# A change to a kernel

A Trainium2 kernel in Tile. Each change is traced through the code before it is run; then its result is given, and at the end why.

## The inputs

From the reference program:

~~~python
D_MODEL = 2048
BATCH = 1
SEQ = 256
DEPTH = 1
PLE_DIM = 256
ATTN_HEADS = 8
ATTN_HEAD_DIM = 128
ATTN_BLOCK = 128
MLSTM_HEADS = 4
MLSTM_QK_DIM = 128
MLSTM_V_DIM = 256
MLSTM_CHUNK = 64
CONV_WIDTH = 4
ATTN_WIDTH = ATTN_HEADS * ATTN_HEAD_DIM
MLSTM_QK_WIDTH = MLSTM_HEADS * MLSTM_QK_DIM
MLSTM_WIDTH = MLSTM_HEADS * MLSTM_V_DIM
MIX_WIDTH = ATTN_WIDTH + MLSTM_WIDTH
D_FF = -(-8 * D_MODEL // (3 * 256)) * 256
IN_WIDTHS = (ATTN_WIDTH, ATTN_WIDTH, ATTN_WIDTH, ATTN_HEADS,
             MLSTM_QK_WIDTH, MLSTM_QK_WIDTH, MLSTM_WIDTH, MLSTM_HEADS, MLSTM_HEADS, MLSTM_WIDTH)
IN_COLS = sum(IN_WIDTHS)
EPS = 1e-6
kernel_name = 'fox_mlstm_parallel_hybrid_block'
_first_inputs = setup_inputs
_narrow_inputs = setup_inputs
~~~

The reference program's inputs, by name, type and shape:

~~~text
x: float32 [1, 256, 2048]
p: float32 [1, 1, 256, 256]
w_norm_mix: float32 [1, 2048]
w_in: float32 [1, 2048, 6160]
fox_f_bias: float32 [1, 8]
q_norm_w: float32 [1, 128]
k_norm_w: float32 [1, 128]
mlstm_conv_w: float32 [1, 4, 1024]
mlstm_conv_b: float32 [1, 1024]
mlstm_i_bias: float32 [1, 4]
mlstm_f_bias: float32 [1, 4]
mlstm_out_norm_w: float32 [1, 1024]
w_out: float32 [1, 2048, 2048]
w_norm_ffn: float32 [1, 2048]
w_ffn_gate: float32 [1, 2048, 5632]
w_ffn_up: float32 [1, 2048, 5632]
w_ffn_down: float32 [1, 5632, 2048]
w_norm_ple: float32 [1, 2048]
w_ple_gate: float32 [1, 2048, 2048]
w_ple_proj: float32 [1, 256, 2048]
w_ple_post_norm: float32 [1, 2048]
~~~

## The kernel

This version passes the check below.

~~~python
from contextlib import ExitStack, contextmanager
import concourse.bass as bass
import concourse.tile as tile
from concourse import mybir
from concourse.masks import make_identity
F32 = mybir.dt.float32
F32R = mybir.dt.float32r
BF16 = mybir.dt.bfloat16
I32 = mybir.dt.int32
AF = mybir.ActivationFunctionType
ALU = mybir.AluOpType
AX = mybir.AxisListType
P = 128
EPS = 1e-6
NEG = -1e30
def block_kernel(ctx, tc, x, p, w_norm_mix, w_in, fox_f_bias, q_norm_w, k_norm_w, conv_w, conv_b,
                 i_bias, f_bias, out_norm_w, w_out, w_norm_ffn, w_gate, w_up, w_down, w_norm_ple,
                 w_ple_gate, w_ple_proj, w_ple_post, out):
    nc = tc.nc
    x, p, out = x[0], p[0, 0], out[0]
    w_in, w_out, w_gate, w_up, w_down = w_in[0], w_out[0], w_gate[0], w_up[0], w_down[0]
    w_ple_gate, w_ple_proj = w_ple_gate[0], w_ple_proj[0]
    D = x.shape[1]
    DFF = w_gate.shape[1]
    KD = D // P
    const = ctx.enter_context(tc.tile_pool(name="const", bufs=1))
    res = ctx.enter_context(tc.tile_pool(name="res", bufs=1))
    act = ctx.enter_context(tc.tile_pool(name="act", bufs=8))
    wpool = ctx.enter_context(tc.tile_pool(name="wpool", bufs=4))
    quads = ctx.enter_context(tc.tile_pool(name="quads", bufs=2))
    small = ctx.enter_context(tc.tile_pool(name="small", bufs=2))
    ps = ctx.enter_context(tc.tile_pool(name="ps", bufs=2, space=bass.MemoryType.PSUM))
    ident = const.tile([P, P], F32, name="ident")
    make_identity(nc, ident)
    rows_a = const.tile([16, P], F32, name="rows_a")
    nc.sync.dma_start(out=rows_a, in_=w_norm_mix[0].rearrange("(a c) -> a c", c=P))
    warm = const.tile([P, 1], F32, name="warm")
    nc.vector.memset(warm, 0.0)
    nc.scalar.activation(warm, warm, AF.Copy)
    xres = res.tile([P, 2, D], F32, name="xres")
    x_v = x.rearrange("(b p) k -> p b k", p=P)
    def load_x(c0, c1):
        nc.sync.dma_start(out=xres[:, :, c0:c1], in_=x_v[:, :, c0:c1])
    rows_b = const.tile([82, P], F32, name="rows_b")
    def load_rows_b():
        r0 = 0
        for src in (w_norm_ffn[0], w_norm_ple[0], out_norm_w[0], conv_w[0].rearrange("t c -> (t c)"), conv_b[0],
                    q_norm_w[0], k_norm_w[0]):
            nr = src.shape[0] // P
            nc.sync.dma_start(out=rows_b[r0:r0 + nr, :], in_=src.rearrange("(a c) -> a c", c=P))
            r0 += nr
        for c0, src in ((0, fox_f_bias[0]), (8, f_bias[0]), (12, i_bias[0])):
            nc.sync.dma_start(out=gb[:, c0:c0 + src.shape[0]], in_=src.partition_broadcast(P))
    gb = const.tile([P, 16], F32, name="gb")
    vec_a = const.tile([P, 16], F32, name="vec_a")
    vec_b = const.tile([P, 82], F32, name="vec_b")
    def load_vec(rows, vec, n):
        t = ps.tile([P, 512], F32, name="tr")
        nc.tensor.transpose(t[:, 0:n], rows, ident[0:n, 0:n])
        nc.vector.tensor_copy(vec, t[:, 0:n])
    v_ffn, v_ple, v_on, v_cw, v_cb = 0, 16, 32, 40, 72
    v_q, v_k = 80, 81
    @contextmanager
    def in_order(engines):
        traced = nc.cur_bb.bb.instructions
        start = len(traced)
        yield
        last = {}
        for ins in list(traced[start:]):
            if ins.engine in engines:
                if ins.engine in last:
                    tc.add_manual_dep(ins, last[ins.engine].name,
                                      mybir.DependencyInfo(mybir.DependencyClass.NoSync, mybir.DependencyReason.DATA),
                                      reason="in_order")
                last[ins.engine] = ins
    def rsqrt(y, ss, scale, shape):
        v = small.tile(shape, F32, name="rs_v")
        t = small.tile(shape, F32, name="rs_t")
        nc.vector.tensor_scalar(v, ss, scale, EPS, ALU.mult, ALU.add)
        nc.vector.tensor_scalar(t.bitcast(I32), v.bitcast(I32), 1, None, ALU.logical_shift_right)
        nc.vector.tensor_scalar(y.bitcast(I32), t.bitcast(I32), -1, 0x5f3759df, ALU.mult, ALU.add)
        for _ in range(3):
            nc.vector.tensor_tensor(t, y, y, op=ALU.mult)
            nc.vector.scalar_tensor_tensor(t, v, -0.5, t, op0=ALU.mult, op1=ALU.mult)
            nc.vector.scalar_tensor_tensor(y, t, 1.5, y, op0=ALU.add, op1=ALU.mult)
    def sumsq(dst, src):
        sq = small.tile([P, 512], BF16, name="sq")
        n = src.shape[-1]
        nc.scalar.activation(sq[:, 0:n], src, AF.Square, accum_out=dst)
    def new_act():
        return (act.tile([P, 4, 256], F32R, name="act_h"), act.tile([P, 4, 256], F32R, name="act_l"))
    def split(dst, k, nk, src, scale=None):
        hi, lo = dst[0][:, k:k + nk, :], dst[1][:, k:k + nk, :]
        if scale is None:
            nc.scalar.copy(hi, src)
            nc.vector.tensor_tensor(lo, src, hi.bitcast(F32), op=ALU.subtract)
        else:
            nc.scalar.activation(hi, src, AF.Copy, scale=scale)
            nc.vector.scalar_tensor_tensor(lo, src, scale, hi.bitcast(F32), op0=ALU.mult, op1=ALU.subtract)
    bg = []
    class Task:
        def __init__(self, steps, after=()):
            self.steps, self.after, self.done = steps, after, False
            bg.append(self)
        def step(self):
            if next(self.steps, bg) is bg:
                self.done = True
                bg.remove(self)
    def advance(count):
        for t in [t for t in bg if all(a.done for a in t.after)][:count]:
            t.step()
    made_by = {}
    def transpose_pair(srcs):
        t = ps.tile([P, 2, 256], F32, name="tr")
        for j in range(2):
            for b in range(2):
                nc.tensor.transpose(t[:, j, b * P:(b + 1) * P], srcs(b, j), ident)
        return t
    def transpose_in(dst, srcs, k0, scales):
        n = len(scales)
        for j0 in range(0, n, 2):
            if j0:
                yield
            t = transpose_pair(lambda b, j: srcs(b, j0 + j))
            if scales[j0] is None:
                split(dst, k0 + j0, 2, t)
            else:
                for j in range(2):
                    split(dst, k0 + j0 + j, 1, t[:, j:j + 1, :], scales[j0 + j])
    def block_transpose(dst, srcs):
        for b in range(2):
            src = srcs(b).rearrange("p (k c) -> p k c", c=P)
            for i in range(4):
                yield
                for j in range(4):
                    nc.vector.transpose(dst[32 * j:32 * j + 32, :, b * P + 32 * i:b * P + 32 * i + 32],
                                        src[32 * i:32 * i + 32, :, 32 * j:32 * j + 32])
    def scratch():
        return quads.tile([P, 4, 256], F32, name="quad")
    def split_by_blocks(dst, tmp, srcs, scales):
        yield from block_transpose(tmp, srcs)
        for k in range(0, 4, 2):
            yield
            if scales[k] is None:
                split(dst, k, 2, tmp[:, k:k + 2, :])
            else:
                for j in (k, k + 1):
                    split(dst, j, 1, tmp[:, j:j + 1, :], scales[j])
    def linear(w, acts, c0, n, pieces=None, before=None, load=None, width=2):
        po = [ps.tile([P, 512], F32, name=f"acc{b}") for b in range(2)]
        total = w.shape[0] // P
        if pieces is None:
            step = 1024 // n if n < 512 else 2
            pieces = [(k, min(step, total - k)) for k in range(0, total, step)]
        count = 0
        for kt, nk in pieces:
            if before is None:
                advance(width)
            def piece(name, dt):
                return wpool.tile([P, 1024], dt, name=name)[:, 0:nk * n].rearrange("p (k n) -> p k n", k=nk)
            if load is not None:
                load(kt)
            wr = piece("wr", F32)
            nc.sync.dma_start(out=wr, in_=w[kt * P:(kt + nk) * P, c0:c0 + n].rearrange("(k p) n -> p k n", p=P))
            wh, wl = piece("wh", F32R), piece("wl", F32R)
            nc.scalar.copy(wh, wr)
            nc.vector.tensor_tensor(wl, wr, wh.bitcast(F32), op=ALU.subtract)
            if before is not None:
                before(kt, nk)
            for j in range(nk):
                ah, al = acts[(kt + j) // 4]
                while id(ah) in made_by and not made_by[id(ah)].done:
                    advance(2)
                kk = (kt + j) % 4
                count += 1
                for b in range(2):
                    s = slice(b * P, (b + 1) * P)
                    nc.tensor.matmul(po[b][:, 0:n], ah[:, kk, s], wh[:, j, :], start=count == 1, stop=False)
                    nc.tensor.matmul(po[b][:, 0:n], ah[:, kk, s], wl[:, j, :], start=False, stop=False)
                    nc.tensor.matmul(po[b][:, 0:n], al[:, kk, s], wh[:, j, :], start=False, stop=count == total)
        return [t[:, 0:n] for t in po]
    with tc.tile_pool(name="mixp", bufs=1) as mp:
        acts_x = [new_act() for _ in range(4)]
        qs_w = const.tile([P, 1], F32, name="qs_w")
        ss_x = const.tile([P, 2, 4], F32, name="ss_x")
        rstd1 = const.tile([P, 2], F32, name="rstd1")
        x_cols = {0: 0, 1: 256, **{k: 256 + k * 128 for k in range(2, KD - 2, 2)}}
        def x_cols_at(kt):
            if kt in x_cols:
                load_x(x_cols[kt], x_cols[kt] + 256)
        x_pairs = iter(range(0, KD, 2))
        def x_pair():
            k = next(x_pairs, None)
            if k is not None:
                for _ in transpose_in(acts_x[k // 4], lambda b, j: xres[:, b, (k + j) * P:(k + j + 1) * P], k % 4,
                                      [vec_a[:, k + j:k + j + 1] for j in range(2)]):
                    pass
        def x_piece(kt, nk):
            if kt != 1:
                x_pair()
        def x_stats():
            for c in range(4):
                for b in range(2):
                    sumsq(ss_x[:, b, c:c + 1], xres[:, b, c * 512:(c + 1) * 512])
            ssr = small.tile([P, 2], F32, name="ssr")
            nc.vector.tensor_reduce(ssr, ss_x, axis=AX.X, op=ALU.add)
            rsqrt(rstd1, ssr, 1.0 / D, [P, 2])
        tasks = {}
        def params():
            load_rows_b()
            yield
            yield
            load_vec(rows_b, vec_b, 82)
            nc.vector.tensor_scalar(qs_w, vec_b[:, v_q:v_q + 1], float(P) ** -0.5, None, ALU.mult)
        def quad(name, bufs):
            return mp.tile([P, 4, 256], F32, name=name, bufs=bufs)
        def qk_norm(s, dT, vec):
            ss = small.tile([P, 2, 4], F32, name="ss_qk")
            rr = small.tile([P, 2, 4], F32, name="r_qk")
            for b in range(2):
                for h in range(4):
                    sumsq(ss[:, b, h:h + 1], s[:, b, h * P:(h + 1) * P])
                yield
            rsqrt(rr, ss, 1.0 / P, [P, 2, 4])
            for b in range(2):
                yield
                sv = s[:, b, :].rearrange("p (h d) -> p h d", d=P)
                nc.vector.tensor_tensor(sv, sv, rr[:, b, :].unsqueeze(2).broadcast_to([P, 4, P]), op=ALU.mult)
            for k in range(0, 4, 2):
                yield
                t = transpose_pair(lambda b, j: s[:, b, (k + j) * P:(k + j + 1) * P])
                nc.scalar.activation(dT[:, k:k + 2, :], t, AF.Copy, scale=vec)
        def qk_proj(c0, which, before=None):
            first = [(0, 1), (1, 1)] + [(k, 2) for k in range(2, KD, 2)]
            if before is None:
                po = linear(w_in, acts_x, c0, 512)
            else:
                with in_order((mybir.EngineType.Activation, mybir.EngineType.DVE)):
                    load_vec(rows_a, vec_a, 16)
                    po = linear(w_in, acts_x, c0, 512, before=before, load=x_cols_at, pieces=first)
                    x_stats()
                tasks["params"] = Task(params())
            s = quad("qs", 2).rearrange("p (b k) t -> p b (k t)", b=2)
            for b in range(2):
                nc.scalar.activation(s[:, b, :], po[b], AF.Copy, scale=rstd1[:, b:b + 1])
            dT = quad("qkT", 4)
            return dT, Task(qk_norm(s, dT, qs_w if which == "q" else vec_b[:, v_k:v_k + 1]), [tasks["params"]])
        q0 = qk_proj(0, "q", x_piece)
        k0 = qk_proj(1024, "k")
        sA = mp.tile([P, 2, 1032], F32, name="m8", bufs=3)
        sB = mp.tile([P, 2, 1032], F32, name="sB")
        for c in range(3):
            po = linear(w_in, acts_x, 3072 + c * 344, 344)
            for b in range(2):
                nc.scalar.activation(sA[:, b, c * 344:(c + 1) * 344], po[b], AF.Copy, scale=rstd1[:, b:b + 1])
        u = mp.tile([P, 8, 259], F32, name="m8", bufs=3)
        cv = mp.tile([P, 8, 256], F32, name="m8", bufs=3)
        nc.gpsimd.memset(u[:, :, 0:3], 0.0)
        def conv(j0):
            t = transpose_pair(lambda b, j: sA[:, b, 8 + (j0 + j) * P:8 + (j0 + j + 1) * P])
            nc.scalar.copy(u[:, j0:j0 + 2, 3:259], t)
            for ch in (j0, j0 + 1):
                for tap in range(4):
                    yield
                    if tap == 0:
                        nc.vector.tensor_scalar(cv[:, ch, :], u[:, ch, 0:256], vec_b[:, v_cw + ch:v_cw + ch + 1],
                                                vec_b[:, v_cb + ch:v_cb + ch + 1], ALU.mult, ALU.add)
                    else:
                        k = v_cw + tap * 8 + ch
                        nc.vector.scalar_tensor_tensor(cv[:, ch, :], u[:, ch, tap:tap + 256], vec_b[:, k:k + 1],
                                                       cv[:, ch, :], op0=ALU.mult, op1=ALU.add)
            yield
            nc.scalar.activation(u[:, j0:j0 + 2, 0:256], cv[:, j0:j0 + 2, :], AF.Sigmoid)
            yield
            nc.vector.scalar_tensor_tensor(cv[:, j0:j0 + 2, :], u[:, j0:j0 + 2, 0:256],
                                           float(P) ** -0.5 if j0 < 4 else 1.0, cv[:, j0:j0 + 2, :],
                                           op0=ALU.mult, op1=ALU.mult)
        convs = [Task(conv(j0), [tasks["params"]]) for j0 in range(0, 8, 2)]
        for c in range(3):
            po = linear(w_in, acts_x, 4104 + c * 344, 344)
            for b in range(2):
                nc.scalar.activation(sB[:, b, c * 344:(c + 1) * 344], po[b], AF.Copy, scale=rstd1[:, b:b + 1])
        ones = mp.tile([P, P], F32, name="ones")
        Ut = mp.tile([P, P], F32, name="Ut")
        Uc = mp.tile([P, P], F32, name="Uc")
        Un = mp.tile([P, P], F32, name="Un")
        Ch = mp.tile([P, P], F32, name="Ch")
        sel = mp.tile([44, 12], F32R, name="sel")
        identb = mp.tile([P, P], BF16, name="identb")
        maskb = mp.tile([P, P], BF16, name="maskb")
        nc.gpsimd.memset(ones, 1.0)
        nc.gpsimd.affine_select(out=Ut, in_=ones, compare_op=ALU.is_ge, fill=0.0, base=0, pattern=[[1, P]],
                                channel_multiplier=-1)
        nc.gpsimd.memset(Ch, -1.0)
        nc.gpsimd.affine_select(out=Ch, in_=Ch, compare_op=ALU.is_ge, fill=0.0, base=63, pattern=[[0, P]],
                                channel_multiplier=-1)
        nc.gpsimd.tensor_tensor(out=Uc, in0=Ut, in1=Ch, op=ALU.add)
        nc.gpsimd.tensor_tensor(out=Un, in0=Ut, in1=ones, op=ALU.subtract)
        nc.gpsimd.memset(maskb, 0.0)
        nc.gpsimd.affine_select(out=maskb, in_=maskb, compare_op=ALU.is_ge, fill=NEG, base=0, pattern=[[-1, P]],
                                channel_multiplier=1)
        make_identity(nc, identb)
        sel0 = mp.tile([44, 12], F32, name="sel0")
        nc.gpsimd.memset(sel0, 0.0)
        for base in (0, -32):
            nc.gpsimd.affine_select(out=sel0, in_=sel0, compare_op=ALU.not_equal, fill=1.0, base=base,
                                    pattern=[[-1, 12]], channel_multiplier=1)
        nc.gpsimd.tensor_copy(sel, sel0)
        z, iz, za, zs, zt, nl = (mp.tile([P, 2, 12], F32, name=n) for n in ("z", "iz", "za", "zs", "zt", "nl"))
        R = mp.tile([44, 384], F32R, name="R")
        ncT = mp.tile([P, 2, 4], F32, name="ncT")
        nBT = mp.tile([P, 2, 4], F32, name="nBT")
        nc.gpsimd.memset(iz, 0.0)
        nc.gpsimd.memset(R.bitcast(F32), 0.0)
        def gates():
            for b in range(2):
                nc.vector.tensor_tensor(z[:, b, 0:8], sA[:, b, 0:8], gb[:, 0:8], op=ALU.add)
                nc.vector.tensor_tensor(z[:, b, 8:12], sB[:, b, 1028:1032], gb[:, 8:12], op=ALU.add)
                nc.vector.tensor_tensor(iz[:, b, 8:12], sB[:, b, 1024:1028], gb[:, 12:16], op=ALU.add)
            nc.vector.scalar_tensor_tensor(za, z, -1.0, z, op0=ALU.mult, op1=ALU.max)
            nc.scalar.activation(za, za, AF.Exp, scale=-1.0)
            yield
            nc.vector.tensor_scalar(zt, za, 2.0, None, ALU.add)
            nc.vector.reciprocal(zt, zt)
            nc.vector.tensor_tensor(zs, za, zt, op=ALU.mult)
            nc.vector.tensor_tensor(za, zs, zs, op=ALU.mult)
            nc.vector.tensor_scalar(zt, za, 1.0 / 15, None, ALU.mult)
            yield
            for d in (13, 11, 9, 7, 5, 3):
                nc.vector.scalar_tensor_tensor(zt, zt, 1.0 / d, za, op0=ALU.add, op1=ALU.mult)
            nc.vector.scalar_tensor_tensor(zs, zt, 1.0, zs, op0=ALU.add, op1=ALU.mult)
            nc.vector.tensor_scalar(zt, z, -1.0, 0.0, ALU.mult, ALU.max)
            nc.vector.scalar_tensor_tensor(nl, zs, 2.0, zt, op0=ALU.mult, op1=ALU.add)
            yield
            pr = ps.tile([P, 512], F32, name="tr")
            for c0, terms in ((0, ((nl, 0, Uc), (iz, 0, ident))),
                              (128, ((nl, 0, Un), (nl, 1, Ch), (iz, 0, ident))),
                              (256, ((nl, 1, Uc), (iz, 1, ident)))):
                for i, (a, b, m) in enumerate(terms):
                    nc.tensor.matmul(pr[0:12, c0:c0 + P], a[:, b, :], m, start=i == 0, stop=i == len(terms) - 1)
            nc.scalar.copy(R[0:12, :], pr[0:12, 0:384])
            nc.vector.tensor_tensor(R[32:44, :], pr[0:12, 0:384], R[0:12, :].bitcast(F32), op=ALU.subtract)
            yield
            pt = ps.tile([P, 512], F32, name="tr")
            for b in range(2):
                nc.tensor.matmul(pt[:, b * 4:b * 4 + 4], Uc, nl[:, b, 8:12], start=True, stop=True)
            nc.tensor.matmul(pt[:, 8:12], Ut, nl[:, 0, 8:12], start=True, stop=True)
            nc.tensor.matmul(pt[:, 12:16], ones, nl[:, 0, 8:12], start=True, stop=False)
            nc.tensor.matmul(pt[:, 12:16], Ut, nl[:, 1, 8:12], start=False, stop=True)
            nc.vector.tensor_copy(ncT, pt[:, 0:8].rearrange("p (b h) -> p b h", b=2))
            nc.vector.tensor_copy(nBT, pt[:, 8:16].rearrange("p (b h) -> p b h", b=2))
        gates_done = Task(gates())
        NK = (P, 2 * P)
        def bias_mms(t, b, h, start):
            r0 = 0 if b == 0 else 128
            nc.tensor.matmul(t[:, b, 0:NK[b]], sel[:, h:h + 1].broadcast_to([44, P]), R[:, r0:r0 + NK[b]], start=start, stop=False)
            nc.tensor.matmul(t[:, b, b * P:(b + 1) * P], identb, maskb, start=False, stop=True)
        def transpose_probs(src):
            t = ps.tile([P, 512], F32, name="tr")
            nc.tensor.transpose(t[:, 0:128], src[:, 0, 0:P], ident)
            nc.tensor.transpose(t[:, 128:256], src[:, 1, 0:P], ident)
            nc.tensor.transpose(t[:, 256:384], src[:, 1, P:2 * P], ident)
            d = mp.tile([P, 384], F32, name="probT", bufs=2)
            nc.scalar.copy(d, t[:, 0:384])
            return d
        ssh = mp.tile([P, 2, 4], F32, name="ssh")
        rh = mp.tile([P, 2, 4], F32, name="rh")
        def mlstm(h):
            pD = ps.tile([P, 2, 256], F32, name="sc")
            for b in range(2):
                bias_mms(pD, b, 8 + h, True)
            pS = ps.tile([P, 2, 256], F32, name="sc")
            for b in range(2):
                nc.tensor.matmul(pS[:, b, 0:NK[b]], cv[:, h, b * P:(b + 1) * P], cv[:, 4 + h, 0:NK[b]], start=True, stop=True)
            mx = small.tile([P, 2], F32, name="mx")
            eb = small.tile([P, 2], F32, name="eb")
            em = small.tile([P, 2], F32, name="em")
            den = small.tile([P, 2], F32, name="den")
            for b in range(2):
                nc.vector.tensor_reduce(mx[:, b:b + 1], pD[:, b, 0:NK[b]], axis=AX.X, op=ALU.max)
            nc.vector.tensor_tensor(mx, mx, ncT[:, :, h], op=ALU.subtract)
            nc.vector.scalar_tensor_tensor(mx, nBT[:, :, h], -1.0, mx, op0=ALU.mult, op1=ALU.max)
            nc.vector.scalar_tensor_tensor(eb, ncT[:, :, h], -1.0, mx, op0=ALU.mult, op1=ALU.subtract)
            nc.scalar.activation(em, mx, AF.Exp, scale=-1.0)
            W = mp.tile([P, 2, 256], F32, name="prob", bufs=2)
            for b in range(2):
                nc.scalar.activation(W[:, b, 0:NK[b]], pD[:, b, 0:NK[b]], AF.Exp, bias=eb[:, b:b + 1])
                nc.vector.scalar_tensor_tensor(W[:, b, 0:NK[b]], pS[:, b, 0:NK[b]], 1.0, W[:, b, 0:NK[b]],
                                               op0=ALU.mult, op1=ALU.mult, accum_out=den[:, b:b + 1])
            nc.vector.scalar_tensor_tensor(den, den, -1.0, den, op0=ALU.mult, op1=ALU.max)
            nc.vector.tensor_tensor(den, den, em, op=ALU.max)
            nc.vector.reciprocal(den, den)
            yield
            WT = transpose_probs(W)
            yield
            ph = ps.tile([P, 2, 256], F32, name="tr")
            vs = slice(h * 256, (h + 1) * 256)
            nc.tensor.matmul(ph[:, 0, :], WT[:, 0:128], sB[:, 0, vs], start=True, stop=True)
            nc.tensor.matmul(ph[:, 1, :], WT[:, 128:256], sB[:, 0, vs], start=True, stop=False)
            nc.tensor.matmul(ph[:, 1, :], WT[:, 256:384], sB[:, 1, vs], start=False, stop=True)
            for b in range(2):
                nc.scalar.activation(hm[:, b, vs], ph[:, b, :], AF.Copy, scale=den[:, b:b + 1])
                sumsq(ssh[:, b, h:h + 1], hm[:, b, vs])
        hm = mp.tile([P, 2, 1024], F32, name="m8", bufs=3)
        def hm_norm():
            rsqrt(rh, ssh, 1.0 / 256, [P, 2, 4])
            yield
        heads = [Task(mlstm(h), [gates_done] + convs) for h in range(4)]
        hm_done = Task(hm_norm(), heads)
        acts_m = [None] * 4
        def attn(h, qT, kT, v):
            t = ps.tile([P, 2, 256], F32, name="sc")
            for b in range(2):
                nc.tensor.matmul(t[:, b, 0:NK[b]], qT[:, h % 4, b * P:(b + 1) * P], kT[:, h % 4, 0:NK[b]], start=True,
                                 stop=False)
                bias_mms(t, b, h, False)
            nm = small.tile([P, 2], F32, name="nm")
            rsum = small.tile([P, 2], F32, name="rsum")
            pb = mp.tile([P, 2, 256], F32, name="prob", bufs=2)
            for b in range(2):
                nc.vector.tensor_reduce(nm[:, b:b + 1], t[:, b, 0:NK[b]], axis=AX.X, op=ALU.max, negate=True)
                nc.scalar.activation(pb[:, b, 0:NK[b]], t[:, b, 0:NK[b]], AF.Exp, bias=nm[:, b:b + 1],
                                     accum_out=rsum[:, b:b + 1])
            nc.vector.reciprocal(rsum, rsum)
            for b in range(2):
                nc.vector.tensor_scalar(pb[:, b, 0:NK[b]], pb[:, b, 0:NK[b]], rsum[:, b:b + 1], None, ALU.mult)
            yield
            pT = transpose_probs(pb)
            yield
            o = ps.tile([P, 1, 256], F32, name="tr")
            vs = slice((h % 4) * P, (h % 4 + 1) * P)
            nc.tensor.matmul(o[:, 0, :], v[:, 0, vs], pT[:, 0:256], start=True, stop=False)
            nc.tensor.matmul(o[:, 0, 128:256], v[:, 1, vs], pT[:, 256:384], start=False, stop=True)
            split(acts_m[h // 4], h % 4, 1, o)
        for half in range(2):
            (qT, q_done), (kT, k_done) = (qk_proj(512, "q"), qk_proj(1536, "k")) if half else (q0, k0)
            po = linear(w_in, acts_x, 2048 + half * 512, 512)
            v = mp.tile([P, 2, 512], F32, name="v", bufs=2)
            for b in range(2):
                nc.scalar.activation(v[:, b, :], po[b], AF.Copy, scale=rstd1[:, b:b + 1])
            acts_m[half] = new_act()
            for h in range(4):
                made_by[id(acts_m[half][0])] = Task(attn(half * 4 + h, qT, kT, v), [q_done, k_done, gates_done])
        sg = mp.tile([P, 2, 1024], F32, name="m8", bufs=3)
        def gated(c, po):
            for b in range(2):
                nc.scalar.activation(sg[:, b, c * 512:(c + 1) * 512], po[b], AF.Sigmoid, scale=rstd1[:, b:b + 1])
            for b in range(2):
                for h in (2 * c, 2 * c + 1):
                    vs = slice(h * 256, (h + 1) * 256)
                    nc.vector.scalar_tensor_tensor(sg[:, b, vs], hm[:, b, vs], rh[:, b, h:h + 1], sg[:, b, vs],
                                                   op0=ALU.mult, op1=ALU.mult)
            yield
            yield from transpose_in(acts_m[2 + c], lambda b, j: sg[:, b, c * 512 + j * P:c * 512 + (j + 1) * P], 0,
                                    [vec_b[:, v_on + c * 4 + j:v_on + c * 4 + j + 1] for j in range(4)])
        for c in range(2):
            po = linear(w_in, acts_x, 5136 + c * 512, 512)
            acts_m[2 + c] = new_act()
            made_by[id(acts_m[2 + c][0])] = Task(gated(c, po), [hm_done])
        def residual(w, acts, voff, name, pieces=None, blocks=False):
            ss = const.tile([P, 2, 4], F32, name="ss_" + name)
            rstd = const.tile([P, 2], F32, name="rstd_" + name)
            def after(c, dst):
                scales = [vec_b[:, voff + c * 4 + j:voff + c * 4 + j + 1] for j in range(4)]
                if blocks:
                    yield from split_by_blocks(dst, scratch(), lambda b: xres[:, b, c * 512:(c + 1) * 512], scales)
                else:
                    yield
                    yield from transpose_in(dst, lambda b, j: xres[:, b, c * 512 + j * P:c * 512 + (j + 1) * P], 0, scales)
                for b in range(2):
                    sumsq(ss[:, b, c:c + 1], xres[:, b, c * 512:(c + 1) * 512])
                if c == 3:
                    ssr = small.tile([P, 2], F32, name="ssr")
                    nc.vector.tensor_reduce(ssr, ss, axis=AX.X, op=ALU.add)
                    rsqrt(rstd, ssr, 1.0 / D, [P, 2])
            nxt = []
            for c in range(4):
                cs = slice(c * 512, (c + 1) * 512)
                po = linear(w, acts, c * 512, 512, pieces=pieces, width=1 if pieces else 2)
                for b in range(2):
                    nc.vector.tensor_tensor(xres[:, b, cs], po[b], xres[:, b, cs], op=ALU.add)
                nxt.append(new_act())
                made_by[id(nxt[c][0])] = Task(after(c, nxt[c]))
            return nxt, rstd
        acts_h, rstd2 = residual(w_out, acts_m, v_ffn, "ffn")
    NG = DFF // 512
    with tc.tile_pool(name="ffnp", bufs=1) as fp:
        acts_g = []
        def after_up(dst, gg):
            yield from split_by_blocks(dst, scratch(), lambda b: gg[b], [None] * 4)
        for c in range(NG):
            pg = linear(w_gate, acts_h, c * 512, 512, width=1)
            gg = [None, None]
            for b in range(2):
                gg[b] = fp.tile([P, 512], F32, name=f"gg{b}", bufs=2)
                r = rstd2[:, b:b + 1]
                nc.scalar.activation(gg[b], pg[b], AF.Sigmoid, scale=r)
                nc.vector.scalar_tensor_tensor(gg[b], pg[b], r, gg[b], op0=ALU.mult, op1=ALU.mult)
            pu = linear(w_up, acts_h, c * 512, 512, width=1)
            for b in range(2):
                nc.vector.scalar_tensor_tensor(gg[b], pu[b], rstd2[:, b:b + 1], gg[b], op0=ALU.mult, op1=ALU.mult)
            if c < 4:
                acts_g.append(new_act())
            else:
                acts_g.append((fp.tile([P, 4, 256], F32R, name=f"gh{c}"), fp.tile([P, 4, 256], F32R, name=f"gl{c}")))
            made_by[id(acts_g[c][0])] = Task(after_up(acts_g[c], gg))
        p_sb = fp.tile([P, 512], F32, name="gg0", bufs=2).rearrange("p (b k) -> p b k", b=2)
        nc.sync.dma_start(out=p_sb, in_=p.rearrange("(b p) k -> p b k", p=P))
        acts_p = (fp.tile([P, 2, 256], F32R, name="ph"), fp.tile([P, 2, 256], F32R, name="pl"))
        for _ in transpose_in(acts_p, lambda b, j: p_sb[:, b, j * P:(j + 1) * P], 0, [None] * 2):
            pass
        e = []
        def e_norm():
            ss_e = const.tile([P, 2, 4], F32, name="ss_e")
            rstd_e = const.tile([P, 2], F32, name="rstd_e")
            for c in range(4):
                for b in range(2):
                    sumsq(ss_e[:, b, c:c + 1], e[c][:, b, :])
                yield
            ssr = small.tile([P, 2], F32, name="ssr")
            nc.vector.tensor_reduce(ssr, ss_e, axis=AX.X, op=ALU.add)
            rsqrt(rstd_e, ssr, 1.0 / D, [P, 2])
            for c in range(4):
                cs = slice(c * 512, (c + 1) * 512)
                wpost = fp.tile([P, 512], F32, name="wpost")
                nc.sync.dma_start(out=wpost, in_=w_ple_post[0, cs].partition_broadcast(P))
                for b in range(2):
                    yield
                    nc.vector.scalar_tensor_tensor(e[c][:, b, :], e[c][:, b, :], rstd_e[:, b:b + 1], wpost,
                                                   op0=ALU.mult, op1=ALU.mult)
        def e_chunks():
            for c in range(4):
                po = linear(w_ple_proj, [acts_p], c * 512, 512)
                e.append(act.tile([P, 2, 512], F32, name="act_h"))
                for b in range(2):
                    nc.scalar.copy(e[c][:, b, :], po[b])
            Task(e_norm())
        order = [(k, 2) for k in list(range(16, 4 * NG, 2)) + list(range(0, 16, 2))]
        acts_h3, rstd3 = residual(w_down, acts_g, v_ple, "ple", pieces=order, blocks=True)
        e_chunks()
        out_v = out.rearrange("(b p) n -> p b n", p=P)
        for c0, n in ((0, 512), (512, 512), (1024, 512), (1536, 256), (1792, 256)):
            cs = slice(c0, c0 + n)
            po = linear(w_ple_gate, acts_h3, c0, n)
            for b in range(2):
                g = fp.tile([P, 512], F32, name=f"gg{b}", bufs=2)[:, 0:n]
                nc.scalar.activation(g, po[b], AF.Sigmoid, scale=rstd3[:, b:b + 1])
                nc.vector.tensor_tensor(g, g, e[c0 // 512][:, b, c0 % 512:c0 % 512 + n], op=ALU.mult)
                nc.vector.tensor_tensor(g, g, xres[:, b, cs], op=ALU.add)
                (nc.scalar if b else nc.sync).dma_start(out=out_v[:, b, cs], in_=g)
_INS = ['x', 'p', 'w_norm_mix', 'w_in', 'fox_f_bias', 'q_norm_w', 'k_norm_w', 'mlstm_conv_w', 'mlstm_conv_b',
        'mlstm_i_bias', 'mlstm_f_bias', 'mlstm_out_norm_w', 'w_out', 'w_norm_ffn', 'w_ffn_gate', 'w_ffn_up',
        'w_ffn_down', 'w_norm_ple', 'w_ple_gate', 'w_ple_proj', 'w_ple_post_norm']
_OUTS = [((1, 256, 2048), 'float32')]
def kernel(**inputs):
    import numpy as _np
    import concourse.bacc as _bacc
    import concourse.tile as _tile
    from concourse import mybir as _mybir
    from concourse.bass_utils import run_bass_kernel_spmd as _run
    nc = _bacc.Bacc("TRN2", target_bir_lowering=False, num_devices=1, dynamic_dma_scratch_size=2048)
    arrays, args = {}, []
    for name in _INS:
        a = _np.ascontiguousarray(inputs[name])
        arrays[f"in_{name}_dram"] = a
        args.append(nc.dram_tensor(f"in_{name}_dram", a.shape, _mybir.dt.from_np(a.dtype), kind="ExternalInput").ap())
    for i, (shape, dtype) in enumerate(_OUTS):
        dt = _mybir.dt.from_np(_np.dtype(dtype))
        args.append(nc.dram_tensor(f"out_{i}_dram", shape, dt, kind="ExternalOutput").ap())
    with _tile.TileContext(nc) as tc, ExitStack() as ctx:
        block_kernel(ctx, tc, *args)
    r = _run(nc, [arrays], core_ids=[0])
    return r.results[0]["out_0_dram"]
~~~

## The check

Each version is built for the chip and then run in the instruction-level simulator with its race detector on. The run must end, and the outputs must be finite and agree with the reference within bounds. A version can fail by a data race, a semaphore race, a deadlock, NaN or inf, wrong values, a read of memory that it has not written, or a refusal by the build. The simulator fills memory that was never written with NaN and refuses most reads of bytes that still belong to an earlier tile. Tile gives a tile its slot at its first write; tiles of one tag take their slots in the order in which the code first writes them, while other ready work may be reordered; a deadlock over slots is found when the kernel is built.

## Change 1, to the kernel above

~~~diff
--- before.py
+++ after.py
@@ -32,13 +32,12 @@
     ps = ctx.enter_context(tc.tile_pool(name="ps", bufs=2, space=bass.MemoryType.PSUM))
     ident = const.tile([P, P], F32, name="ident")
     make_identity(nc, ident)
-    rows_a = const.tile([16, P], F32, name="rows_a")
-    nc.sync.dma_start(out=rows_a, in_=w_norm_mix[0].rearrange("(a c) -> a c", c=P))
     warm = const.tile([P, 1], F32, name="warm")
     nc.vector.memset(warm, 0.0)
     nc.scalar.activation(warm, warm, AF.Copy)
     xres = res.tile([P, 2, D], F32, name="xres")
     x_v = x.rearrange("(b p) k -> p b k", p=P)
+    rows_a = const.tile([16, P], F32, name="rows_a")
     def load_x(c0, c1):
         nc.sync.dma_start(out=xres[:, :, c0:c1], in_=x_v[:, :, c0:c1])
     rows_b = const.tile([82, P], F32, name="rows_b")
@@ -89,14 +88,17 @@
         nc.scalar.activation(sq[:, 0:n], src, AF.Square, accum_out=dst)
     def new_act():
         return (act.tile([P, 4, 256], F32R, name="act_h"), act.tile([P, 4, 256], F32R, name="act_l"))
-    def split(dst, k, nk, src, scale=None):
-        hi, lo = dst[0][:, k:k + nk, :], dst[1][:, k:k + nk, :]
-        if scale is None:
+    def split(dst, k, nk, src, scales=None):
+        if scales is None:
+            hi, lo = dst[0][:, k:k + nk, :], dst[1][:, k:k + nk, :]
             nc.scalar.copy(hi, src)
             nc.vector.tensor_tensor(lo, src, hi.bitcast(F32), op=ALU.subtract)
-        else:
-            nc.scalar.activation(hi, src, AF.Copy, scale=scale)
-            nc.vector.scalar_tensor_tensor(lo, src, scale, hi.bitcast(F32), op0=ALU.mult, op1=ALU.subtract)
+            return
+        for j in range(nk):
+            nc.scalar.activation(dst[0][:, k + j, :], src[:, j, :], AF.Copy, scale=scales[j])
+        for j in range(nk):
+            nc.vector.scalar_tensor_tensor(dst[1][:, k + j, :], src[:, j, :], scales[j],
+                                           dst[0][:, k + j, :].bitcast(F32), op0=ALU.mult, op1=ALU.subtract)
     bg = []
     class Task:
         def __init__(self, steps, after=()):
@@ -116,17 +118,12 @@
             for b in range(2):
                 nc.tensor.transpose(t[:, j, b * P:(b + 1) * P], srcs(b, j), ident)
         return t
-    def transpose_in(dst, srcs, k0, scales):
-        n = len(scales)
+    def transpose_in(dst, srcs, k0, n, scales=None):
         for j0 in range(0, n, 2):
             if j0:
                 yield
             t = transpose_pair(lambda b, j: srcs(b, j0 + j))
-            if scales[j0] is None:
-                split(dst, k0 + j0, 2, t)
-            else:
-                for j in range(2):
-                    split(dst, k0 + j0 + j, 1, t[:, j:j + 1, :], scales[j0 + j])
+            split(dst, k0 + j0, 2, t, scales and scales[j0:j0 + 2])
     def block_transpose(dst, srcs):
         for b in range(2):
             src = srcs(b).rearrange("p (k c) -> p k c", c=P)
@@ -137,15 +134,11 @@
                                         src[32 * i:32 * i + 32, :, 32 * j:32 * j + 32])
     def scratch():
         return quads.tile([P, 4, 256], F32, name="quad")
-    def split_by_blocks(dst, tmp, srcs, scales):
+    def split_by_blocks(dst, tmp, srcs, scales=None):
         yield from block_transpose(tmp, srcs)
         for k in range(0, 4, 2):
             yield
-            if scales[k] is None:
-                split(dst, k, 2, tmp[:, k:k + 2, :])
-            else:
-                for j in (k, k + 1):
-                    split(dst, j, 1, tmp[:, j:j + 1, :], scales[j])
+            split(dst, k, 2, tmp[:, k:k + 2, :], scales and scales[k:k + 2])
     def linear(w, acts, c0, n, pieces=None, before=None, load=None, width=2):
         po = [ps.tile([P, 512], F32, name=f"acc{b}") for b in range(2)]
         total = w.shape[0] // P
@@ -188,16 +181,17 @@
         def x_cols_at(kt):
             if kt in x_cols:
                 load_x(x_cols[kt], x_cols[kt] + 256)
+            if kt == 0:
+                nc.sync.dma_start(out=rows_a, in_=w_norm_mix[0].rearrange("(a c) -> a c", c=P))
         x_pairs = iter(range(0, KD, 2))
         def x_pair():
             k = next(x_pairs, None)
             if k is not None:
-                for _ in transpose_in(acts_x[k // 4], lambda b, j: xres[:, b, (k + j) * P:(k + j + 1) * P], k % 4,
+                for _ in transpose_in(acts_x[k // 4], lambda b, j: xres[:, b, (k + j) * P:(k + j + 1) * P], k % 4, 2,
                                       [vec_a[:, k + j:k + j + 1] for j in range(2)]):
                     pass
         def x_piece(kt, nk):
-            if kt != 1:
-                x_pair()
+            x_pair()
         def x_stats():
             for c in range(4):
                 for b in range(2):
@@ -235,7 +229,7 @@
             if before is None:
                 po = linear(w_in, acts_x, c0, 512)
             else:
-                with in_order((mybir.EngineType.Activation, mybir.EngineType.DVE)):
+                with in_order((mybir.EngineType.PE, mybir.EngineType.Activation, mybir.EngineType.DVE)):
                     load_vec(rows_a, vec_a, 16)
                     po = linear(w_in, acts_x, c0, 512, before=before, load=x_cols_at, pieces=first)
                     x_stats()
@@ -451,7 +445,7 @@
                     nc.vector.scalar_tensor_tensor(sg[:, b, vs], hm[:, b, vs], rh[:, b, h:h + 1], sg[:, b, vs],
                                                    op0=ALU.mult, op1=ALU.mult)
             yield
-            yield from transpose_in(acts_m[2 + c], lambda b, j: sg[:, b, c * 512 + j * P:c * 512 + (j + 1) * P], 0,
+            yield from transpose_in(acts_m[2 + c], lambda b, j: sg[:, b, c * 512 + j * P:c * 512 + (j + 1) * P], 0, 4,
                                     [vec_b[:, v_on + c * 4 + j:v_on + c * 4 + j + 1] for j in range(4)])
         for c in range(2):
             po = linear(w_in, acts_x, 5136 + c * 512, 512)
@@ -466,7 +460,7 @@
                     yield from split_by_blocks(dst, scratch(), lambda b: xres[:, b, c * 512:(c + 1) * 512], scales)
                 else:
                     yield
-                    yield from transpose_in(dst, lambda b, j: xres[:, b, c * 512 + j * P:c * 512 + (j + 1) * P], 0, scales)
+                    yield from transpose_in(dst, lambda b, j: xres[:, b, c * 512 + j * P:c * 512 + (j + 1) * P], 0, 4, scales)
                 for b in range(2):
                     sumsq(ss[:, b, c:c + 1], xres[:, b, c * 512:(c + 1) * 512])
                 if c == 3:
@@ -487,7 +481,7 @@
     with tc.tile_pool(name="ffnp", bufs=1) as fp:
         acts_g = []
         def after_up(dst, gg):
-            yield from split_by_blocks(dst, scratch(), lambda b: gg[b], [None] * 4)
+            yield from split_by_blocks(dst, scratch(), lambda b: gg[b])
         for c in range(NG):
             pg = linear(w_gate, acts_h, c * 512, 512, width=1)
             gg = [None, None]
@@ -507,7 +501,7 @@
         p_sb = fp.tile([P, 512], F32, name="gg0", bufs=2).rearrange("p (b k) -> p b k", b=2)
         nc.sync.dma_start(out=p_sb, in_=p.rearrange("(b p) k -> p b k", p=P))
         acts_p = (fp.tile([P, 2, 256], F32R, name="ph"), fp.tile([P, 2, 256], F32R, name="pl"))
-        for _ in transpose_in(acts_p, lambda b, j: p_sb[:, b, j * P:(j + 1) * P], 0, [None] * 2):
+        for _ in transpose_in(acts_p, lambda b, j: p_sb[:, b, j * P:(j + 1) * P], 0, 2):
             pass
         e = []
         def e_norm():
~~~

### Trace

1. The hunks in order, without judgement.
- Setup: the `dma_start` filling `rows_a` from `w_norm_mix` leaves its place after `make_identity`. The `const.tile([16, P])` call moves below `x_v`.
- `split`: takes a list `scales` and loops over `nk`, with ScalarE instructions first and then VectorE.
- `transpose_in`: takes `n` and optional `scales`, and calls `split` once per PSUM pair (tag `tr`).
- `split_by_blocks`: the same treatment, on `quad` scratch.
- `x_cols_at`: at `kt == 0` it now also starts the `rows_a` DMA, after `load_x`.
- `x_piece`: loses `if kt != 1`, so pairs run one piece earlier.
- `in_order`: the engine tuple gains PE.
- Call sites in `gated`, `residual`, `after_up` and `acts_p`: arguments updated.

2. `split`, old against new. The old scaled call used `t[:, j:j + 1, :]` against `hi` of shape [P, 1, 256]. The new one uses `src[:, j, :]` and `dst[0][:, k + j, :]`, both [P, 256]. For k=2, nk=2 it writes planes 2 and 3, as the two old calls did. `hi` is still written before the subtraction reads it. PSUM is read by ScalarE and VectorE, which the Trainium skill's PSUM page allows, and VectorE has one PSUM tensor input. The scale stays a [P, 1] column of `vec_a` or `vec_b`. The operands are legal and the values unchanged.

3. Do all callers of `split` match? `attn` calls `split(acts_m[h // 4], h % 4, 1, o)` with no scales, and so takes the first branch, unchanged. In `transpose_in`, `scales and scales[j0:j0 + 2]` on a four-item list gives items 0-1 and then 2-3. On None it gives None. In `split_by_blocks`, k=0 and k=2 give the same slices. `after_up` passes nothing, so both halves are unscaled, as `[None] * 4` gave. For `acts_p`, n=2 makes one pair, planes 0 and 1. These call sites agree.

4. The shift of the x pairs. The pieces are `(0,1), (1,1), (2,2), (4,2), ..., (14,2)`, nine in all; the pairs are k = 0, 2, ..., 14, eight in all.
- kt=0: load 0..255, pair 0 reads 0..255.
- kt=1: load 256..511, pair 2 reads 256..511.
- kt=2: `x_cols[2] = 512`, pair 4 reads 512..767.
- kt=6: `x_cols[6] = 1024`, pair 8 reads 1024..1279.
- kt=12: `x_cols[12] = 1792`, pair 14 reads 1792..2047.
- kt=14: no load, and `next(x_pairs, None)` returns None.

Does any pair read columns not yet loaded? In `linear`, `load(kt)` precedes `before(kt, nk)`, and each load covers exactly the pair of that trip. The matmuls of kt=1 need plane 1, from pair 0; those of kt=14 need planes 14 and 15, written at kt=12. All x reads follow their writes in trace order.

5. PE in `in_order`. Each edge runs from an instruction to the previous one of its engine in trace order, so data edges inside the block point the same way. Transposes take `tr` slots in trace order, two at a time, and each slot is freed by ScalarE and VectorE reads traced before the next reuse. For pair 4, the first `tr` slot waits on pair 0's or an adjacent reader, all earlier in their own chains. No backward edge appears from this tuple alone.

6. The moved `rows_a` write. Its only writer is now
`nc.sync.dma_start(out=rows_a, in_=w_norm_mix[0]...)` inside `x_cols_at`, under `if kt == 0`. `x_cols_at` is reached only as `load=x_cols_at` of `linear`, at `load(kt)`. Who reads `rows_a`, and when? The block in `qk_proj` is:
`load_vec(rows_a, vec_a, 16)`
`po = linear(w_in, acts_x, c0, 512, before=before, load=x_cols_at, pieces=first)`
The first line stands above the second and is not touched by the diff. `load_vec` issues `nc.tensor.transpose(t[:, 0:n], rows, ident[0:n, 0:n])` at once; it is neither a generator nor a Task. The transpose of all 16 rows is therefore traced before any write to `rows_a` exists.

7. Could an earlier line or the scheduler supply the bytes? The removed setup DMA was the only other writer; no memset touches `rows_a`, and `load_rows_b` fills `rows_b`. Dependencies follow trace order: with the read first, the later DMA becomes a write after a read, so it is made to wait for the transpose instead of feeding it. `in_order` also starts its PE chain with that transpose. There is no order in which the data arrives first. `rows_a` also has no first write, and hence no slot from one, when the transpose is met.

8. Consequence. The transpose takes [16, 128] of unwritten SBUF, which the simulator holds as NaN; `vec_a` would carry it to every scaled `split` of x. The read itself comes before any bad output. Whether the builder objects at trace time to a tile without a write is not settled here.

9. Remaining place: `vec_b` is still filled by `params()`, where `load_rows_b()` runs before `load_vec(rows_b, vec_b, 82)`, so it keeps the right order. That contrast confirms the `rows_a` pattern is the one broken.

10. Weighing. `split`, the pair shift and the PE chain close. The read of `rows_a` ahead of its only write is certain on every schedule and sits near the start of the kernel. The forecast is a refused read of never-written memory; NaN downstream or a build objection is the less likely label for the same fault.

Verdict before the run: it reads memory that it has not written, or goes out of bounds (chance of passing: 2 in 100).

### Result

The version produced NaN or inf.

~~~text
NonfiniteError: tr_104 has 2048 nan elements, 100%
~~~

## Trying a fix

Step 6 found it: `load_vec(rows_a, vec_a, 16)` precedes its DMA. The transpose fills `t[:, 0:16]` of tag `tr`, 128 x 16 = 2048 elements, all NaN in `tr_104`. The load must come first; moving the reader behind it keeps the DMA after the first x load.

~~~diff
--- before.py
+++ after.py
@@ -184,4 +184,5 @@
             if kt == 0:
                 nc.sync.dma_start(out=rows_a, in_=w_norm_mix[0].rearrange("(a c) -> a c", c=P))
+                load_vec(rows_a, vec_a, 16)
         x_pairs = iter(range(0, KD, 2))
         def x_pair():
@@ -231,5 +232,4 @@
             else:
                 with in_order((mybir.EngineType.PE, mybir.EngineType.Activation, mybir.EngineType.DVE)):
-                    load_vec(rows_a, vec_a, 16)
                     po = linear(w_in, acts_x, c0, 512, before=before, load=x_cols_at, pieces=first)
                     x_stats()
~~~

At `kt == 0` the DMA now precedes the transpose, and `vec_a` is written before `before(kt, nk)` reaches pair 0. The call stays inside `in_order`, and its `tr` tile is still the first of that block, so no slot or tile is added. What the NaN could have hidden is a fault in the PE chain, the earlier pairs or the list form of `split`; all their dependencies point forward in the trace, so a pass is likely. Chance of passing: 93 in 100.

The patched version passed the check.

The pass confirms that `rows_a` had to be written before its transpose is traced, and it bears out the forecast; the patched version was not run on a chip. The patch cures the fault and keeps every part of the change. No other place needs mending.

## Why change 1 failed

Tile derives dependencies from trace order, so a write traced after a read can only wait for that read and never feeds it. That rule, with the stated NaN fill of unwritten memory, decides the case. The original kernel was protected by the `dma_start` at setup, traced long before `load_vec`.

A chip would be harmed too (not run): by the code, `vec_a` would hold whatever bytes SBUF had and scale all of x by them.

The trace in hindsight. The fault was placed rightly, but the predicted symptom was not what the run reported. Steps 6 and 7 decided it. Step 10 is false in "refused read of never-written memory": the read went through, and the finite check reported NaN, the case step 10 called "less likely". Step 8 left a possible builder objection open; the run shows that the program was built all the same. The patched version keeps the new `split`, the pair shift and the PE entry in `in_order`, and it passed, which agrees with steps 2 to 5 for the simulator.

To carry over. When a load moves into a callback, find where the trace calls that callback and check that every reader that needs the loaded bytes is traced after it, because a dependency built from trace order turns a late write into a write after a read.
